# A change to a kernel

A Trainium2 kernel in Tile. Each change is traced through the code before it is run; then its result is given, and at the end why.

## The inputs

From the reference program:

~~~python
D_MODEL = 1024
BATCH = 1
SEQ = 512
DEPTH = 1
DEC_BATCH = 8
DEC_SEQ = 1
PAST_LEN = 4096
PAGE_SIZE = 128
HEAD_SIZE = 64
N_HEADS = D_MODEL // HEAD_SIZE
DECAY_LORA = 64
ICLR_LORA = 64
GATE_LORA = 128
CONV_WIDTH = 3
D_FF = ((8 * D_MODEL // 3 + 127) // 128) * 128
PLE_DIM = 256
SHIFT_COLS = 3 * D_MODEL + DECAY_LORA + ICLR_LORA + GATE_LORA
CONV_COLS = 3 * D_MODEL
GATE_COLS = 2 * D_MODEL
IN_COLS = SHIFT_COLS + CONV_COLS + GATE_COLS
RMS_EPS = 1e-6
GN_EPS = 64e-5
NORM_EPS = 1e-12
kernel_name = "rwkv7_shortconv_gated_hybrid_step"
_drawn_inputs = setup_inputs
def setup_inputs(seed: int = 0) -> dict:
    key = jax.random.key(seed)
    ks = iter(jax.random.split(key, 48))
    f32 = jnp.float32
    nrm = lambda shape, scale: jax.random.normal(next(ks), shape, f32) * scale
    gain = lambda shape: 1.0 + 0.05 * jax.random.normal(next(ks), shape, f32)
    L, D = DEPTH, D_MODEL
    return {
        "x_prompt": nrm((BATCH, SEQ, D), 1.0),
        "x_sample": nrm((DEC_BATCH, DEC_SEQ, D), 1.0),
        "p_prompt": nrm((DEPTH, BATCH, SEQ, PLE_DIM), 1.0),
        "p_sample": nrm((DEPTH, DEC_BATCH, DEC_SEQ, PLE_DIM), 1.0),
        "state_wkv": nrm((L, DEC_BATCH, N_HEADS, HEAD_SIZE, HEAD_SIZE), 0.1),
        "state_shift": nrm((L, DEC_BATCH, SHIFT_COLS), 1.0),
        "state_conv": nrm((L, DEC_BATCH, CONV_WIDTH - 1, D), 0.5),
        "norm_ffn1": gain((L, D)),
        "w_ffn1_gate": nrm((L, D, D_FF), D ** -0.5),
        "w_ffn1_up": nrm((L, D, D_FF), D ** -0.5),
        "w_ffn1_down": nrm((L, D_FF, D), D_FF ** -0.5),
        "norm_mix": gain((L, D)),
        "w_in": nrm((L, D, IN_COLS), D ** -0.5),
        "mu_shift": jax.random.uniform(next(ks), (L, SHIFT_COLS), f32),
        "w_decay_up": nrm((L, DECAY_LORA, D), DECAY_LORA ** -0.5),
        "decay_bias": nrm((L, D), 0.5),
        "w_iclr_up": nrm((L, ICLR_LORA, D), ICLR_LORA ** -0.5),
        "iclr_bias": nrm((L, D), 0.1),
        "w_gate_up": nrm((L, GATE_LORA, D), GATE_LORA ** -0.5),
        "k_k": 0.85 + nrm((L, D), 0.05),
        "k_a": gain((L, D)),
        "r_k": nrm((L, N_HEADS, HEAD_SIZE), 0.1),
        "gn_w": gain((L, D)),
        "gn_b": nrm((L, D), 0.02),
        "conv_w": nrm((L, CONV_WIDTH, D), CONV_WIDTH ** -0.5),
        "w_out": nrm((L, D, D), D ** -0.5),
        "norm_ffn2": gain((L, D)),
        "w_ffn2_gate": nrm((L, D, D_FF), D ** -0.5),
        "w_ffn2_up": nrm((L, D, D_FF), D ** -0.5),
        "w_ffn2_down": nrm((L, D_FF, D), D_FF ** -0.5),
        "norm_ple": gain((L, D)),
        "w_ple_gate": nrm((L, D, D), D ** -0.5),
        "w_ple_proj": nrm((L, PLE_DIM, D), PLE_DIM ** -0.5),
        "norm_final": gain((D,)),
    }
def setup_inputs(seed=0):
    import zlib
    import numpy as np
    out = dict(_drawn_inputs(seed))
    spreads = {}
    factors = {'k_k': 81.296, 'gn_w': 4.448, 'gn_b': 8.0, 'norm_ffn2': 3.294, 'norm_ple': 148.627}
    for name, (base, spread) in spreads.items():
        noise = np.random.default_rng([zlib.crc32(name.encode()), seed]).standard_normal(out[name].shape)
        drawn = base * np.exp(spread * noise) if base else spread * noise
        out[name] = __import__('jax').numpy.asarray(drawn.astype(out[name].dtype))
    for name, factor in factors.items():
        out[name] = (out[name] * factor).astype(out[name].dtype)
    return out
~~~

## The kernel

This version passes the check below. Parts that the changes do not touch are left out, as marked.

~~~python
import math
import numpy as np
import concourse.bass as bass
import concourse.tile as tile
from concourse import mybir
F32 = mybir.dt.float32
F32R = mybir.dt.float32r
I32 = mybir.dt.int32
AF = mybir.ActivationFunctionType
ALU = mybir.AluOpType
AX = mybir.AxisListType
P = 128
D = 1024
NT = 8
T = 512
B = 8
N = T + B
HN = N // 2
DFF = 2816
NF = DFF // P
FH = NF // 2
H = 16
C = 32
NC = T // C
NZ = 26
KAPPA = math.exp(-0.5)
_VECS = [
# ... lines 28 to 31 left out
_VOFF = {}
# ... lines 33 to 36 left out
NV = _o
def rsqrt(eng, pool, x, y):
    a = pool.tile([P, 16], F32, tag="nwt", name="nwt", bufs=2)[:x.shape[0], :x.shape[1]]
    eng.tensor_scalar(y.bitcast(I32), x.bitcast(I32), 1, None, ALU.logical_shift_right)
    eng.tensor_scalar(y.bitcast(I32), y.bitcast(I32), -1, 0x5F3759DF, ALU.mult, ALU.add)
    for _ in range(3):
        eng.scalar_tensor_tensor(a, y, -0.5, y, ALU.mult, ALU.mult)
        eng.tensor_tensor(a, a, x, ALU.mult)
        eng.scalar_tensor_tensor(y, a, 1.5, y, ALU.add, ALU.mult)
def hybrid_step(tc, I, O):
    nc = tc.nc
    from contextlib import ExitStack
    with ExitStack() as top:
        gp = top.enter_context(tc.tile_pool(name="gp", bufs=1))
        wp = top.enter_context(tc.tile_pool(name="wp", bufs=3))
        pp = top.enter_context(tc.tile_pool(name="pp", bufs=1, space=bass.MemoryType.PSUM))
        dp = top.enter_context(tc.tile_pool(name="dp", bufs=1, space=bass.MemoryType.DRAM))
        X = [gp.tile([P, N], F32, tag=f"x{m}", name=f"x{m}") for m in range(NT)]
        vec = gp.tile([P, NV], F32, name="vec")
        cst = gp.tile([P, 2, P], F32, name="cst")
        nc.sync.dma_start(vec, I["vec"])
        nc.sync.dma_start(X[0], I["xT"][0])
        ident, pmask = cst[:, 0, :], cst[:, 1, :]
        def V(name, i=0):
            o, _ = _VOFF[name]
            return vec[:, o + i:o + i + 1]
        def VV(name):
            o, w = _VOFF[name]
            return vec[:, o:o + w]
        def mmps(name):
            return pp.tile([P, 512], F32, tag="mm", name=name, bufs=3)
        def mwps(name):
            return pp.tile([P, 512], F32, tag="mw", name=name, bufs=2)
        turn = [0]
        def fps(name):
            tag, bufs = (("mm", 3), ("mm", 3), ("mm", 3), ("xy", 2), ("xy", 2), ("us", 1))[turn[0] % 6]
            turn[0] += 1
            return pp.tile([P, 512], F32, tag=tag, name=name, bufs=bufs)
        def wload(src, nk, pool=wp, w=8):
            raw = pool.tile([P, w, P], F32, tag="raw", name="raw", bufs=2)
            nc.sync.dma_start(raw[:, :nk, :], src)
            return raw
        def wsplit(raw, nk, lo_eng, pool=wp, w=8):
            hi = pool.tile([P, w, P], F32R, tag="hi", name="hi", bufs=2)
            lo = pool.tile([P, w, P], F32R, tag="lo", name="lo", bufs=2)
            nc.scalar.activation(hi[:, :nk, :], raw[:, :nk, :], AF.Identity)
            lo_eng.tensor_tensor(lo[:, :nk, :], raw[:, :nk, :], hi[:, :nk, :].bitcast(F32), ALU.subtract)
            return hi, lo, nk
        def wprep(src, nk, lo_eng, pool=wp, w=8):
            return wsplit(wload(src, nk, pool, w), nk, lo_eng, pool, w)
        def mm3(ps, w, k, wk, x, cs, first, last):
            hi, lo, _ = w
            nc.tensor.matmul(ps[:, :HN], lhsT=hi[:, wk, :], rhs=x[k][0][:, cs], start=first, stop=False)
            nc.tensor.matmul(ps[:, :HN], lhsT=hi[:, wk, :], rhs=x[k][1][:, cs], start=False, stop=False)
            nc.tensor.matmul(ps[:, :HN], lhsT=lo[:, wk, :], rhs=x[k][0][:, cs], start=False, stop=last)
        HALF = (slice(0, HN), slice(HN, N))
        ALL = slice(0, N)
        def mm(w, x, name, consume, k0=0, k_outer=False):
            nk = w[2]
            ps = [None, None]
            kj = [(k, j) for k in range(nk) for j in range(2)] if k_outer else [(k, j) for j in range(2) for k in range(nk)]
            for k, j in kj:
                if k == 0:
                    ps[j] = fps(f"{name}_{j}")
                mm3(ps[j], w, k, k + k0, x, HALF[j], k == 0, k == nk - 1)
                if k == nk - 1:
                    consume(ps[j][:, :HN], HALF[j])
        def run(jobs, lag=2):
# ... lines 105 to 110 left out
                def later(ps, cs, consume=consume, n=0 if "s" in flags else lag):
                    queue.append((consume, ps, cs))
                    while len(queue) > n:
                        f, a, b = queue.pop(0)
                        f(a, b)
                mm(cur, x, "big", later, k_outer="k" in flags)
            for f, a, b in queue:
                f(a, b)
        def split(pool, k, src, cs, l_eng, scale=1.0):
            h, l = pool[k]
            nc.scalar.activation(h[:, cs], src[:, cs], AF.Identity, scale=scale)
            if isinstance(scale, float):
                l_eng.tensor_tensor(l[:, cs], src[:, cs], h[:, cs].bitcast(F32), ALU.subtract)
            else:
                l_eng.scalar_tensor_tensor(l[:, cs], src[:, cs], scale, h[:, cs].bitcast(F32), ALU.mult, ALU.subtract)
        def pair(pool, k):
            return (pool.tile([P, N], F32R, tag=f"xh{k}", name=f"xh{k}"),
                    pool.tile([P, N], F32R, tag=f"xl{k}", name=f"xl{k}"))
        GT = 87
        GROUPS = (0, GT, HN - GT)
        class Norm:
            def __init__(self, pool, eng=nc.vector):
                self.pool, self.eng = pool, eng
                self.ss = pool.tile([P, N], F32, tag="nss", name="nss")
                self.R = pool.tile([P, N], F32, tag="nR", name="nR")
                self.rs = [None, None]
            def add(self, m, cs=ALL):
                if m == 0:
                    sq = self.ss
                elif cs.start == 0:
                    sq = self.sq = self.pool.tile([P, N], F32, tag="nsq", name="nsq", bufs=2)
                else:
                    sq = self.sq
                nc.scalar.activation(sq[:, cs], X[m][:, cs], AF.Square)
                if m:
                    self.eng.tensor_tensor(self.ss[:, cs], self.ss[:, cs], sq[:, cs], ALU.add)
            def rstd(self):
                for j, cs in enumerate(HALF):
                    ps = mwps("nsum")
                    nc.tensor.matmul(ps[:, :HN], lhsT=V("one").broadcast_to([P, P]), rhs=self.ss[:, cs], start=True, stop=True)
                    nc.scalar.activation(self.R[:, cs], ps[:, :HN], AF.Sqrt, bias=V("eps", 0), scale=1.0 / D)
                    nc.vector.reciprocal(self.R[:, cs], self.R[:, cs])
                return self.R
            def sums(self, j, after=None):
                ps = mwps("nsum")
                self.rs[j] = rs = gp.tile([P, 3], F32, tag="nrs", name="nrs", bufs=2)
                for i, g in enumerate(GROUPS):
                    nc.tensor.matmul(ps[:GT, i:i + 1], lhsT=self.ss[:, j * HN + g:j * HN + g + GT],
                                     rhs=V("one"), start=True, stop=True)
                got = nc.scalar.activation(rs[:GT], ps[:GT, 0:3], AF.Sqrt, bias=V("eps", 0)[:GT], scale=1.0 / D)
                if after is not None:
                    tc.add_manual_dep(got.ins, after.ins.name, mybir.DependencyInfo(
                        mybir.DependencyClass.NoSync, mybir.DependencyReason.DATA), reason="order")
                nc.vector.reciprocal(rs[:GT], rs[:GT])
            def spread(self, j):
                ps = mwps("nR")
                for i, g in enumerate(GROUPS):
                    nc.tensor.matmul(ps[:, g:g + GT], lhsT=self.rs[j][:GT, i:i + 1].broadcast_to([GT, P]),
                                     rhs=ident[:GT, :GT], start=True, stop=True)
                nc.scalar.activation(self.R[:, HALF[j]], ps[:, :HN], AF.Identity)
        def ffn(fp, wg, wu, wd, XS, R, htile, post):
            def prep(src, nk):
                return lambda: wprep(src, nk, nc.vector, fp, FH)
            jobs, rr, keep = [], [], {}
            def on_g(ps, cs):
                if not rr:
                    rr.append(R())
                if cs.start == 0:
                    keep["t"] = fp.tile([P, N], F32, tag="t1", name="t1", bufs=2)
                t1 = keep["t"]
                nc.vector.tensor_tensor(t1[:, cs], ps, rr[0][:, cs], ALU.mult)
                if cs.start:
                    keep["s"] = s = fp.tile([P, N], F32, tag="s", name="s", bufs=2)
                    nc.scalar.activation(s, t1, AF.Silu)
            for half in range(2):
                hs = []
                def on_u(ps, cs, hs=hs):
                    if cs.start == 0:
                        keep["u"] = fp.tile([P, N], F32, tag="u1", name="u1", bufs=2)
                    u1 = keep["u"]
                    nc.vector.tensor_tensor(u1[:, cs], ps, rr[0][:, cs], ALU.mult)
                    if cs.start:
                        nc.vector.tensor_tensor(u1, u1, keep["s"], ALU.mult)
                        hh, hl = htile(len(hs))
                        nc.scalar.activation(hh, u1, AF.Identity)
                        nc.gpsimd.tensor_tensor(hl, u1, hh[:].bitcast(F32), ALU.subtract)
                        hs.append((hh, hl))
                def on_d(ps, cs, m, half=half):
                    nc.vector.scalar_tensor_tensor(X[m][:, cs], ps, 0.5, X[m][:, cs], ALU.mult, ALU.add)
                    if half == 1 and m == NT - 1:
                        post(m, cs)
                    elif half == 1 and cs.start:
                        post(m, ALL)
# ... lines 204 to 210 left out
        ppd = dp.tile([NT, P, N], F32, name="ppd")
        with tc.tile_pool(name="f1", bufs=1) as fp:
            def h1(i):
                return (fp.tile([P, N], F32R, tag="hh", name="hh", bufs=13),
                        fp.tile([P, N], F32R, tag="hl", name="hl", bufs=13))
            warm = fp.tile([P, 1], F32, name="warm")
            nc.gpsimd.memset(warm, 0.0)
            nc.scalar.activation(warm, warm, AF.Identity)
            raw = fp.tile([P, FH, P], F32, tag="raw", name="raw", bufs=2)
            hi = fp.tile([P, FH, P], F32R, tag="hi", name="hi", bufs=2)
            lo = fp.tile([P, FH, P], F32R, tag="lo", name="lo", bufs=2)
# ... lines 222 to 227 left out
            XS = [pair(gp, m) for m in range(NT)]
# ... lines 229 to 248 left out
            for k in range(2):
                t = fp.tile([P, N], F32, tag="u1", name="pt", bufs=2)
# ... lines 251 to 253 left out
            def ple_proj():
                for m in range(NT):
                    w = (pw[m // 4][0], pw[m // 4][1], 2)
                    t = fp.tile([P, N], F32, tag="po", name="po", bufs=2)
                    for j, cs in enumerate(HALF):
                        ps = fps("pp")
                        for k in range(2):
                            mm3(ps, w, k, 2 * (m % 4) + k, px, cs, k == 0, k == 1)
                        nc.scalar.activation(t[:, cs], ps[:, :HN], AF.Identity)
                        if j == 1:
                            nc.sync.dma_start(ppd[m], t)
                        yield
            fill = ple_proj()
            def filler(n):
                for _ in range(n):
                    next(fill, None)
            HS = [pair(gp, m) for m in range(NT)]
# ... lines 271 to 276 left out
            for j, cs in enumerate(HALF):
                for m in range(NT):
                    t = fp.tile([P, HN], F32, tag="hx", name="hx", bufs=3)
# ... lines 280 to 288 left out
        xd = dp.tile([NT, P, N], F32, name="xd")
        YM = []
        for m in range(NT):
            nc.sync.dma_start(xd[m], X[m])
            YM.append(gp.tile([P, N], F32, tag=f"x{m}", name=f"ym{m}"))
        with tc.tile_pool(name="mx", bufs=1) as mp:
            YS = []
            def ysplit(m):
                YS.append(pair(gp, m))
                split(YS, m, YM[m], ALL, nc.vector)
                X[m] = gp.tile([P, N], F32, tag=f"x{m}", name=f"x{m}")
                nc.sync.dma_start(X[m], xd[m])
            def wo_part():
                w = [wprep(I["wo"][m], NT, nc.vector) for m in range(2)]
                ps = [[mmps("wo"), mmps("wo")], [mmps("wo"), pp.tile([P, 512], F32, tag="xy", name="wo", bufs=2)]]
                for k in range(NT):
                    yield ("ys", k)
                    for i in range(2):
                        for j, cs in enumerate(HALF):
                            mm3(ps[i][j], w[i], k, k, YS, cs, k == 0, k == NT - 1)
                    yield 1.3, 0.0
                out.append(ps)
# ... lines 311 to 313 left out
        with tc.tile_pool(name="f2", bufs=1) as fp:
            def h2(i):
                if i < NT:
                    return (gp.tile([P, N], F32R, tag=f"xh{i}", name="hh"),
                            gp.tile([P, N], F32R, tag=f"xl{i}", name="hl"))
                return (fp.tile([P, N], F32R, tag="hh", name="hh", bufs=4),
                        fp.tile([P, N], F32R, tag="hl", name="hl", bufs=4))
            nrm = Norm(fp)
            XS, XS2 = [pair(fp, m) for m in range(NT)], []
            def on_o(ps, cs, m):
                nc.vector.tensor_tensor(X[m][:, cs], X[m][:, cs], ps, ALU.add)
                split(XS, m, X[m], cs, nc.vector, V("g_ffn2", m))
                if m == NT - 1:
                    nrm.add(m, cs)
                elif cs.start:
                    nrm.add(m)
            def post(m, cs):
                if cs.start == 0:
                    XS2.append(pair(fp, m))
                split(XS2, m, X[m], cs, nc.vector, V("g_ple", m))
                nrm2.add(m, cs)
            def prep(src):
                return lambda: wprep(src, NT, nc.vector, fp, FH)
            keep, rr = {}, []
            def on_p(ps, cs, m):
                if not rr:
                    rr.append(nrm2.rstd())
                if cs.start == 0:
                    keep["t"] = fp.tile([P, N], F32, tag="t1", name="t1", bufs=2)
                    keep["s"] = fp.tile([P, N], F32, tag="s", name="s", bufs=2)
                    keep["q"] = fp.tile([P, N], F32, tag="u1", name="pq", bufs=2)
# ... lines 345 to 353 left out
            for m in range(2):
                for j, cs in enumerate(HALF):
                    on_o(out[0][m][j][:, :HN], cs, m)
            jobs = [(prep(I["wo"][m]), YS, lambda ps, cs, m=m: on_o(ps, cs, m), "s" if m == NT - 1 else "")
# ... lines 358 to 364 left out
            o = fp.tile([P, NT, N], F32, name="fo")
            POOL = (1, 3, 5)
# ... lines 367 to 371 left out
            nrm3.spread(1)
            for j, cs in enumerate(HALF):
                for m in range(NT):
                    if m in POOL:
# ... lines 376 to 381 left out
def mix(tc, nc, mp, pp, dp, low0, wprep, mwps, mmps, V, VV, I, O, HS, YM, ysplit, wo_part, ident, pmask):
    hh, hl = [a for a, _ in HS], [b for _, b in HS]
    v1, act, pool = nc.vector, nc.scalar, nc.gpsimd
    sft = mp.tile([P, NZ, B], F32, name="sft")
    cst8 = mp.tile([P, NT, 2, B], F32, tag="a", name="cst8")
    smask = mp.tile([P, T], F32, name="smask")
    nc.sync.dma_start(sft, I["sft"])
    nc.sync.dma_start(cst8, I["cv0"])
    nc.sync.dma_start(smask, I["smask"])
    nsh = mp.tile([P, NZ, B + 1], F32, name="nsh")
    omm = mp.tile([P, NZ], F32, name="omm")
    hka = mp.tile([P, 4, NT], F32, name="hka")
    v1.tensor_scalar(omm, VV("mu"), -1.0, 1.0, ALU.mult, ALU.add)
    v1.tensor_scalar(hka[:, 0, :], VV("k_a"), 0.5, None, ALU.mult)
    v1.tensor_scalar(hka[:, 1, :], VV("k_a"), -0.5, 1.0, ALU.mult, ALU.add)
    v1.tensor_scalar(hka[:, 2, :], VV("db"), 0.5, None, ALU.mult)
    v1.tensor_scalar(hka[:, 3, :], VV("ib"), 0.5, None, ALU.mult)
    v1.tensor_tensor(sft, sft, VV("mu").unsqueeze(2).broadcast_to([P, NZ, B]), ALU.mult)
    csum = mp.tile([P, NT, B], F32, name="csum")
    ctmp = mp.tile([P, NT, B], F32, tag="sg", name="ctmp")
# ... lines 402 to 404 left out
    ncv = mp.tile([P, NT, 2 + 2 * B], F32, name="ncv")
    v1.tensor_copy(ncv[:, :, 2:2 + B], cst8[:, :, 1, :])
    smp = mp.tile([P, 6, NT, B], F32, name="smp")
    bonS = mp.tile([P, NT, B], F32, name="bonS")
    gS = mp.tile([P, NT, B], F32, name="gS")
    HP = (slice(0, 64), slice(64, 128))
    HALF = (slice(0, HN), slice(HN, N))
    def tt(name, bufs=1, w=N):
        return mp.tile([P, w], F32, tag=name, name=name, bufs=bufs)
    def wide(name, shape, bufs=2):
        return mp.tile([P] + shape, F32, tag=name, name=name, bufs=bufs)
    def c3(ap):
        return ap.rearrange("p (c t) -> p c t", t=C)
    def fl(ap):
        return ap.rearrange("p s t -> p (s t)")
    def product(src, consume):
        if src is None:
            for j, cs in enumerate(HALF):
                consume(j, low0[j][:, :HN], cs)
            return
        hi, lo, nk = wprep(src, NT, v1)
        yield 0.0, 0.0
        for j, cs in enumerate(HALF):
            ps = mmps("big")
            for k in range(nk):
                nc.tensor.matmul(ps[:, :HN], lhsT=hi[:, k, :], rhs=hh[k][:, cs], start=k == 0, stop=False)
                nc.tensor.matmul(ps[:, :HN], lhsT=hi[:, k, :], rhs=hl[k][:, cs], start=False, stop=False)
                nc.tensor.matmul(ps[:, :HN], lhsT=lo[:, k, :], rhs=hh[k][:, cs], start=False, stop=k == nk - 1)
                if k == nk - 1:
                    consume(j, ps[:, :HN], cs)
                yield 0.333, 0.0
    def zshift(i, z):
        sh = tt("mp", 1, N + 1)
        pool.memset(sh[:, 0:1], 0.0)
        def consume(j, ps, cs):
            act.activation(sh[:, cs.start + 1:cs.stop + 1], ps, AF.Identity, scale=V("mu", i))
            if j == 1:
                act.activation(nsh[:, i, :], ps[:, HN - B - 1:], AF.Identity)
                v1.tensor_copy(sh[:, T:N], sft[:, i, :])
            v1.scalar_tensor_tensor(z[:, cs], ps, omm[:, i:i + 1], sh[:, cs], ALU.mult, ALU.add)
        return product(None if i == 24 else I["win"][i], consume)
    zz, done = {}, {}
    def rkv(p):
        st = [tt("r", 2), tt("k", 2), tt("v", 2)]
        zz[p] = st
        for q in (1, 0, 2):
            yield from zshift(8 * q + p, st[q])
            done[("rkv"[q], p)] = 0.0
    lora = [mp.tile([P, N], F32R, name=f"lora{i}") for i in range(2)]
    sgd = [mp.tile([P, N], F32R, name=f"sgd{i}") for i in range(2)]
    def lowrank(i):
        z = tt("gt")
        yield from zshift(24 + i, z)
        if i == 0:
            wdi_load(0)
            act.activation(z[0:64], z[0:64], AF.Tanh)
            parts(z, *lora)
        else:
            act.activation(z, z, AF.Tanh, scale=0.5)
            v1.tensor_scalar(z, z, 0.5, 0.5, ALU.mult, ALU.add)
            parts(z, *sgd)
# ... lines 466 to 468 left out
        def on_c(j, ps, cs):
            act.activation(cc[:, cs], ps, AF.Identity)
# ... lines 471 to 474 left out
        def on_u(j, ps, cs):
            v1.tensor_tensor(cu[:, cs.start + 2:cs.stop + 2], cc[:, cs], ps, ALU.mult)
            if j == 1:
                pool.tensor_copy(ncv[:, p, 0:2], cu[:, T:T + 2])
                pool.tensor_copy(ncv[:, p, 2 + B:], cu[:, T + 2:])
                act.activation(y, cu[:, 2:], AF.Identity, scale=V("cw2", p))
                v1.scalar_tensor_tensor(y[:, :T], cu[:, 1:T + 1], V("cw1", p), y[:, :T], ALU.mult, ALU.add)
                v1.scalar_tensor_tensor(y[:, :T], cu[:, 0:T], V("cw0", p), y[:, :T], ALU.mult, ALU.add)
                v1.tensor_tensor(y[:, T:], y[:, T:], csum[:, p, :], ALU.add)
        yield from product(I["win"][42 + p], on_u)
        def on_b(j, ps, cs):
            v1.scalar_tensor_tensor(y[:, cs], y[:, cs], 0.5, ps, ALU.mult, ALU.mult)
        yield from product(I["win"][26 + p], on_b)
        th = tt("gt")
        def on_g(j, ps, cs):
            act.activation(th[:, cs], ps, AF.Tanh, scale=0.5)
            if j == 0:
                first.setdefault(p, "conv")
            if first[p] == "conv":
                v1.scalar_tensor_tensor(YM[p][:, cs], th[:, cs], 1.0, y[:, cs], ALU.add, ALU.mult)
            else:
                v1.scalar_tensor_tensor(y[:, cs], th[:, cs], 1.0, y[:, cs], ALU.add, ALU.mult)
                ts = slice(cs.start, min(cs.stop, T))
                pool.tensor_tensor(YM[p][:, ts], YM[p][:, ts], y[:, ts], ALU.add)
                if j == 1:
                    pool.tensor_copy(YM[p][:, T:], y[:, T:])
# ... lines 501 to 504 left out
        def on_g(j, ps, cs):
            act.activation(th[:, cs], ps, AF.Tanh, scale=0.5)
            ts = slice(cs.start, min(cs.stop, T))
            if j == 0:
                first.setdefault(p, "gate")
            if first[p] == "gate":
                v1.scalar_tensor_tensor(YM[p][:, ts], th[:, ts], 1.0, y1s[p][:, ts], ALU.add, ALU.mult)
            else:
                v1.scalar_tensor_tensor(th[:, ts], th[:, ts], 1.0, y1s[p][:, ts], ALU.add, ALU.mult)
                pool.tensor_tensor(YM[p][:, ts], YM[p][:, ts], th[:, ts], ALU.add)
            if j == 1:
                v1.scalar_tensor_tensor(gS[:, p, :], th[:, T:], 1.0, gS[:, p, :], ALU.add, ALU.mult)
        yield from product(I["win"][50 + p], on_g)
    mid, both = {}, {}
    st_out = {}
    GT = 104
    GROUPS = (slice(0, 4 * GT), slice(4 * GT, N))
    def parts(src, hi, lo):
        act.activation(hi, src, AF.Identity)
        pool.tensor_tensor(lo, src, hi.bitcast(F32), ALU.subtract)
        return hi, lo
    def t2(name, w=N, tags=(None, None)):
        return [mp.tile([P, w], F32R, tag=t or name + x, name=name + x) for x, t in zip("hl", tags)]
    def small(w, x, cs, name, rows=slice(0, P)):
        ps = mwps(name)
        terms = [(w[0], x[0]), (w[0], x[1])] + [(y, x[0]) for y in w[1:]]
        for i, (a, b) in enumerate(terms):
            nc.tensor.matmul(ps[:, :HN], lhsT=a[rows], rhs=b[rows, cs], start=i == 0, stop=i == len(terms) - 1)
        return ps[:, :HN]
    blkr = mp.tile([P, P], F32R, name="blkr")
# ... lines 535 to 539 left out
    def wdi_load(p):
        raw = tt("wdi", 1, P)
        nc.sync.dma_start(raw, I["wdi"][:, p * P:(p + 1) * P])
        ups[p] = parts(raw, *t2("wd", P))
    def stage(p):
# ... lines 545 to 548 left out
        for cs in HALF:
            ps, ps2 = (small(wdi, lora, cs, x, rows) for x, rows in zip(("dec", "icl"), HP))
            act.activation(sg[:, cs], ps, AF.Tanh, bias=hka[:, 2, p:p + 1], scale=0.5)
            act.activation(a[:, cs], ps2, AF.Tanh, bias=hka[:, 3, p:p + 1], scale=0.5)
# ... lines 553 to 558 left out
        eL = mp.tile([P, NC, C + 1], F32, tag="eL", name="eL")
        BK = mp.tile([P, NC, 2, C], F32, tag="BK", name="BK")
        ei = BK[:, :, 1, :]
        pool.memset(eL[:, :, 0:1], 1.0)
        act.activation(eL[:, :, 1:], c3(cum), AF.Exp, scale=-KAPPA)
# ... lines 564 to 568 left out
        ps = mwps("kn")
        for i in range(5):
            nc.tensor.matmul(ps[:GT, 2 * i:2 * i + 2], lhsT=kn[:, i * GT:i * GT + GT], rhs=heads, start=True, stop=True)
        rs = mp.tile([P, 10], F32, tag="rs", name="rs", bufs=2)
        yield 0.5, 0.5
        rx = mp.tile([P, 10], F32, tag="rx", name="rx", bufs=2)
        v1.tensor_scalar(rx[:GT], ps[:GT, 0:10], 1e-24, None, ALU.max)
        rsqrt(v1, mp, rx[:GT], rs[:GT])
        yield 0.0, 2.0
        if p > 3:
            yield ("fin", p - 4) if p % 2 else ("gate", p - 3)
        yield ("r", p)
        if p % 2 == 0:
            both[p // 2] = [wide(n, [NC, 2, 64]) for n in ("AR", "UV")]
        ar, uv = both[p // 2]
        AR, UV = ar[:, :, p % 2, :].rearrange("p c (s t) -> p c s t", s=2), uv[:, :, p % 2, :]
        W = wide("W", [NC, 128], 4)
        lam = mp.tile([P, NC], F32, tag="lam", name="lam", bufs=4)
        v1.tensor_copy(lam, eL[:, :, C])
        v1.tensor_tensor(AR[:, :, 1, :], c3(r[:, :T]), eL[:, :, 1:], ALU.mult)
        kk = kn
        kps = [mwps("kn") for _ in GROUPS]
        for cs, ps in zip(GROUPS, kps):
            for g in range(cs.start, cs.stop, GT):
                i = g // GT
                for h, hp in enumerate(HP):
                    nc.tensor.matmul(ps[hp, g - cs.start:g - cs.start + GT], rhs=ident[:GT, :GT], start=True, stop=True,
                                     lhsT=rs[:GT, 2 * i + h:2 * i + h + 1].broadcast_to([GT, 64]))
        for cs, ps in zip(GROUPS, kps):
            v1.scalar_tensor_tensor(kk[:, cs], k[:, cs], V("k_k", p), ps[:, :cs.stop - cs.start], ALU.mult, ALU.mult)
        yield 1.0, 1.0
        v1.scalar_tensor_tensor(AR[:, :, 0, :], c3(kk[:, :T]), -1.0, eL[:, :, 0:C], ALU.mult, ALU.mult)
        yield 0.0, 1.5
        v1.scalar_tensor_tensor(a, a, 1.0, kk, ALU.add, ALU.mult)
        yield 0.0, 1.0
        v1.scalar_tensor_tensor(BK[:, :, 0, :], c3(a[:, :T]), 0.5, ei, ALU.mult, ALU.mult)
        v1.tensor_tensor(ei, c3(km[:, :T]), ei, ALU.mult)
        yield 0.0, 1.0
        sps = [mwps("sc") for _ in range(2)]
        for c0, ps in zip(range(0, NC, 8), sps):
            for c in range(c0, c0 + 8):
                o = (c - c0) * 64
                for hp in HP:
                    nc.tensor.matmul(ps[hp, o:o + 64], lhsT=fl(BK[hp, c]), rhs=ar[hp, c, p % 2, :], start=True, stop=True)
        for c0, ps in zip(range(0, NC, 8), sps):
            v1.tensor_tensor(W[:, c0:c0 + 8, 0:64], ps.rearrange("p (c x) -> p c x", x=64),
                             pmask[:, 0:64].unsqueeze(1).broadcast_to([P, 8, 64]), ALU.mult)
        yield 2.8, 1.2
        dm = dp.tile([2, NC, C, CH], F32, tag="dm", name="dm", bufs=2)
# ... lines 618 to 620 left out
        for s in range(2):
            pool.tensor_tensor(BK[:, :, s, :], BK[:, :, s, :], eL[:, :, C:C + 1].broadcast_to([P, NC, C]), ALU.mult)
        yield ("v", p)
        for i, src in ((0, r), (2, km), (3, vv), (4, kk)):
            pool.tensor_copy(smp[:, i, p, :], src[:, T:])
        v1.tensor_scalar(smp[:, 5, p, :], a[:, T:], 0.5, None, ALU.mult)
        rk = tt("sg")
        v1.scalar_tensor_tensor(rk, r, V("r_k", p), km, ALU.mult, ALU.mult)
# ... lines 629 to 631 left out
        for cs, ps in [(cs, small((blkr,), rk, cs, "bon")) for cs in HALF]:
            v1.tensor_tensor(bon[:, cs], vv[:, cs], ps, ALU.mult)
        yield 0.5, 1.0
        pool.tensor_copy(bonS[:, p, :], bon[:, T:])
        v3 = c3(vv[:, :T])
        for h in range(2):
            for x in range(2):
                src = slice(64 * h + C * x, 64 * h + C * x + C)
                v1.transpose(UV[64 * h + C:64 * h + 64, :, C * x:C * x + C], v3[src])
                yield 0.0, 0.6
                for i in range(2):
                    v1.transpose(W[64 * h + C * i:64 * h + C * i + C, :, 64 + C * x:64 + C * x + C], BK[src, :, i, :])
                    yield 0.0, 0.6
        mid[p] = (W, lam, bon, dm)
    F4 = mp.tile([P, 8, C], F32, name="F4")
    Nz = mp.tile([P, NC, C], F32, name="Nz")
    pool.memset(F4, 0.0)
    pool.memset(Nz, 0.0)
    CH = C // 2
    UP = (slice(0, C), slice(64, 64 + C))
    def view(x, off, *dims):
        return bass.AP(x.tensor, x.offset + off, [x.ap[0]] + [list(d) for d in dims])
    def invert(p):
        W, lam, bon, dm = mid.pop(p)
        df = dp.tile([2, NC, C, C], F32, tag="df", name="df", bufs=2)
        Mr = mp.tile([P, C, CH], F32, tag="Mr", name="Mr")
        for g in range(4):
            nc.sync.dma_start(Mr[32 * g:32 * g + 32], dm.rearrange("h c j t -> (h c) j t"))
        for h in range(2):
            nc.sync.dma_start(Nz[64 * h:64 * h + CH, :, CH:], W[64 * h:64 * h + CH, :, CH:C])
        yield 0.0, 3.0
        ft = mp.tile([P, 2, 4, CH], F32, tag="ft", name="ft")
        FB, MB = 4 * C + CH, CH * CH
        for g in range(4):
            gsl = slice(32 * g, 32 * g + 32)
            v1.tensor_copy(view(F4[gsl], 0, (FB, 2), (C, 4), (1, CH)), view(Mr[gsl], g, (MB, 2), (4, 4), (CH, CH)))
        yield 0.0, 1.0
# ... lines 669 to 678 left out
        for g in range(4):
            nc.sync.dma_start(df.rearrange("h c (q g) t -> g (h c) q t", g=4)[g], F4[32 * g:32 * g + 32])
        for h, up in enumerate(UP):
            nc.sync.dma_start(W[up, :, 0:C], df[h].rearrange("c j t -> j c t"))
        yield 0.0, 6.0
        banks = []
        for c0 in range(0, NC, 8):
            ps = mwps("ft")
            for i in range(4):
                for odd in range(2):
                    for up in UP:
                        c = c0 + 2 * i + odd
                        qd = slice(up.start + C * odd, up.stop + C * odd)
                        nc.tensor.matmul(ps[qd, i * 128:i * 128 + 96], lhsT=W[up, c, 0:C], rhs=W[up, c, C:],
                                         start=i == 0, stop=False, skip_group_check=True)
                        nc.tensor.matmul(ps[qd, i * 128 + 96:(i + 1) * 128], lhsT=Nz[up, c, :], rhs=W[up, c, 0:C],
                                         start=False, stop=False, skip_group_check=True)
            banks.append(ps)
        yield 2.0, 0.8
        for c0, ps in zip(range(0, NC, 8), banks):
            GM = mp.tile([P, 4, 128], F32, tag="Mr", name="GM")
            act.activation(fl(GM), ps, AF.Identity)
            yield 0.0, 0.8
            for i in range(4):
                for odd in range(2):
                    for up in UP:
                        qd = slice(up.start + C * odd, up.stop + C * odd)
                        nc.tensor.matmul(ps[qd, i * 128:i * 128 + 96], lhsT=GM[qd, i, 96:], rhs=GM[qd, i, 0:96],
                                         start=False, stop=True, skip_group_check=True)
            for odd in range(2):
                for up in UP:
                    act.activation(W[up, c0 + odd:c0 + 8:2, C:], ps[up.start + C * odd:up.stop + C * odd].rearrange(
                        "p (c x) -> p c x", x=128)[:, :, 0:96], AF.Identity)
            yield 0.6, 0.8
        st_out[p] = (W, lam, bon)
    def scan(q):
        AR, UV = both[q]
        W, lam, _ = zip(st_out[2 * q], st_out[2 * q + 1])
        Y = AR
        S, prev = mp.tile([P, 2, 64], F32, tag="S", name="S", bufs=3), None
        pool.memset(S, 0.0)
        def at(ps, rows, e):
            return ps[rows, 64 * e:64 * e + 64]
        def cols(ps, rows):
            return ps[rows, 0:128].rearrange("p (e x) -> p e x", e=2)
        def y_part(c, xy):
            for e in range(2):
                for hp in HP:
                    nc.tensor.matmul(at(xy, slice(hp.start + C, hp.stop), e), lhsT=W[e][hp, c, C:64],
                                     rhs=UV[hp, c, e, :], start=False, stop=True, skip_group_check=True)
        def y_out(c, xy):
            if c % 2 == 0:
                act.activation(Y[:, c // 2], cols(xy, slice(0, P)), AF.Identity)
            else:
                for hp in HP:
                    act.activation(Y[hp.start:hp.start + C, c // 2], cols(xy, slice(hp.start + C, hp.stop)), AF.Identity)
        for c in range(NC):
            xy = pp.tile([P, 512], F32, tag="xy", name="xy", bufs=2)
            for e in range(2):
                for hp in HP:
                    nc.tensor.matmul(at(xy, hp, e), lhsT=AR[hp, c, e, :], rhs=S[hp, e, :], start=e == 0, stop=False,
                                     skip_group_check=True)
            for e in range(2):
                for h in range(2):
                    up, kp = slice(64 * h, 64 * h + C), slice(64 * h + C, 64 * h + 64)
                    nc.tensor.matmul(at(xy, up, e), lhsT=W[e][kp, c, 0:C], rhs=UV[kp, c, e, :], start=False, stop=True,
                                     skip_group_check=True)
            for up in (slice(0, C), slice(64, 64 + C)):
                v1.tensor_copy(UV[up, c], cols(xy, up))
            if c:
                y_part(c - 1, prev)
                y_out(c - 1, prev)
            prev = xy
            yield 0.76, 0.8
            ds = pp.tile([P, 512], F32, tag="us", name="ds")
            for e in range(2):
                for hp in HP:
                    nc.tensor.matmul(at(ds, hp, e), lhsT=W[e][hp, c, 64:], rhs=UV[hp, c, e, :], start=True, stop=True)
            S1 = mp.tile([P, 2, 64], F32, tag="S", name="S", bufs=3)
            for e in range(2):
                v1.scalar_tensor_tensor(S1[:, e, :], S[:, e, :], lam[e][:, c:c + 1], at(ds, slice(0, P), e),
                                        ALU.mult, ALU.add)
            S = S1
            yield 0.32, 0.8
        y_part(NC - 1, prev)
        y_out(NC - 1, prev)
        nc.sync.dma_start(O["wkvp"][2 * q:2 * q + 2].rearrange("q p v -> p q v"), S)
        yield 0.2, 0.5
    def fin(p):
# ... lines 768 to 771 left out
        NH = NC // 2
        Y = both[p // 2][0][:, :NH, p % 2, :]
        st = mp.tile([P, NH], F32, tag="st", name="st")
        y1 = both[p // 2][0][:, NH:].rearrange("p c e v -> p (c e v)")[:, p % 2 * T:p % 2 * T + T]
        y2 = y1.rearrange("p (c v) -> p c v", v=64)
        b1 = st.unsqueeze(2).broadcast_to([P, NH, 64])
        v1.tensor_reduce(st, Y, AX.X, ALU.add)
        v1.tensor_scalar(st, st, 1.0 / 64, None, ALU.mult)
        yield 0.0, 1.0
        v1.tensor_tensor(Y, Y, b1, ALU.subtract)
# ... lines 782 to 789 left out
        yield 0.0, 1.0
        ps = mwps("yt")
        for c in range(NH):
            for hp in HP:
                nc.tensor.matmul(ps[hp, c * 64:(c + 1) * 64], lhsT=Y[hp, c, :], rhs=pmask[hp, 64:128],
                                 start=True, stop=True)
        act.activation(y1, ps, AF.Identity, scale=V("gn_w", p), bias=V("gn_b", p))
        pool.tensor_tensor(y1, y1, bon[:, :T], ALU.add)
        yield 1.4, 2.3
        for j, (cs, ps) in enumerate([(cs, small(gup, sgd, cs, "gu")) for cs in HALF]):
            ts = slice(cs.start, min(cs.stop, T))
            v1.scalar_tensor_tensor(y1[:, ts], y1[:, ts], 0.5, ps[:, :ts.stop - ts.start], ALU.mult, ALU.mult)
            if j == 1:
# ... lines 803 to 805 left out
    def sample():
        sdr = dp.tile([6, B, D], F32, name="sdr")
        for i in range(6):
            sg = mp.tile([B, 2, 512], F32, tag="BK", name="stg")
            for q in range(2):
                ps = mwps("st")
                for x in range(4):
                    nc.tensor.transpose(ps[0:B, x * P:(x + 1) * P], smp[:, i, 4 * q + x, :], ident)
                act.activation(sg[:, q, :], ps[0:B, :], AF.Identity)
                yield 0.43, 0.5
            nc.sync.dma_start(sdr[i], sg.rearrange("b q x -> b (q x)"))
        sv = mp.tile([P, 6, 64], F32, tag="km", name="sv")
        nc.sync.dma_start(sv, sdr.rearrange("i b (h k) -> (b h) i k", k=64))
        yield 0.0, 5.0
        ys = mp.tile([P, 64], F32, tag="eL", name="ys")
        VB = 8
        def kb(i):
            return sv[:, i:i + 1, :].broadcast_to([P, VB, 64])
        def vb(ap):
            return ap.unsqueeze(2).broadcast_to([P, VB, 64])
        for q in range(64 // VB):
            S = mp.tile([P, VB, 64], F32, tag="a" if q % 2 else "kn", name="sS")
            t = mp.tile([P, VB, 64], F32, tag="sg" if q % 2 else "mp", name="sT")
            sa = mp.tile([P, VB], F32, tag="sa", name="sa", bufs=2)
            vs = slice(q * VB, (q + 1) * VB)
            nc.sync.dma_start(S, I["wkv"][:, vs, :])
            v1.tensor_tensor(t, S, kb(4), ALU.mult)
# ... lines 833 to 844 left out
        sm = mp.tile([P, 2], F32, name="sm")
        sq = mp.tile([P, 64], F32, name="sq")
        v1.tensor_reduce(sm[:, 0:1], ys, AX.X, ALU.add)
        v1.tensor_scalar(sm[:, 0:1], sm[:, 0:1], 1.0 / 64, None, ALU.mult)
        v1.tensor_scalar(ys, ys, sm[:, 0:1], None, ALU.subtract)
        act.activation(sq, ys, AF.Square)
# ... lines 851 to 854 left out
        ydr = dp.tile([B, D], F32, name="ydr")
        nc.sync.dma_start(ydr.rearrange("b (h k) -> (b h) k", k=64), ys)
        yb = mp.tile([B, D], F32, tag="BK", name="yb")
        nc.sync.dma_start(yb, ydr)
        yield 0.0, 6.0
        ps = mwps("ysT")
        for p in range(NT):
            nc.tensor.transpose(ps[:, p * B:(p + 1) * B], yb[:, p * P:(p + 1) * P], ident[0:B, 0:B])
        yS = mp.tile([P, NT, B], F32, tag="ft", name="yS")
        def bc(n):
            return VV(n).unsqueeze(2).broadcast_to([P, NT, B])
# ... lines 866 to 871 left out
    def ys(m):
        v1.tensor_tensor(gS[:, m, :], gS[:, m, :], yS_out[0][:, m, :], ALU.mult)
        v1.tensor_tensor(YM[m][:, T:], YM[m][:, T:], gS[:, m, :], ALU.add)
        ysplit(m)
        yield 0.0, 0.7
    LAG = 1.2
    WIN, DENSE, LIGHT = 8.0, 5500, 0.3
# ... lines 879 to 885 left out
    def needs(kind, p):
        return {"stage": [("k", p)],
                "invert": [("stage", p)],
                "scan": [("invert", 2 * p), ("invert", 2 * p + 1)],
                "fin": [("scan", p // 2)] + [("gate", p - 2)] * (p > 1),
                "sample": [("stage", NT - 1)],
                "ys": [("gate", p), ("sample", 0)] + [(x, NT - 1) for x in ("rkv", "conv", "gate")],
                "wo": [("gate", NT - 1), ("conv", NT - 1)],
                "rkv": [("stage", p - 2)] * (p > 1),
                "gate": [("fin", p)]}.get(kind, [])
    def ok(key):
        return all(x in done for x in needs(*key))
# ... lines 898 to 907 left out
        for row, q in todo.items():
# ... lines 909 to 914 left out
        for row in (["big"] if thin and t > 4 else []) + list(todo):
# ... lines 916 to 939 left out
_OUTS = {
# ... lines 941 to 943 left out
def _constants():
    f = np.float32
    i = np.arange(P)
    ident = np.eye(P, dtype=f)
    blk = (i[:, None] // 64 == i[None, :] // 64).astype(f)
    s, j = (i // C) % 2, i % C
    pmask = np.where(s[None, :] == 0, j[:, None] < j[None, :], j[:, None] <= j[None, :]).astype(f)
    pmask[:, 64:] = (i[:, None] + 32) % 64 == i[None, :64]
    cst = np.stack([ident, pmask], 1)
    smask = np.tile((np.arange(T) % C != 0).astype(f), (P, 1))
    eps = np.tile(np.array([1e-6, 64e-5], f), (P, 1))
    return np.ascontiguousarray(cst), blk, smask, eps
def _tiles(w):
    k, m = w.shape
    return np.ascontiguousarray(w.reshape(k // P, P, m // P, P).transpose(2, 1, 0, 3))
# ... lines 959 to 982 left out
def _unpack(r):
    y = r["y"].reshape(D, N)
    wkvp = r["wkvp"].reshape(NT, 2, 64, 64).transpose(0, 1, 3, 2).reshape(1, 1, H, 64, 64)
    nsh = r["nsh"].transpose(1, 0, 2).reshape(NZ * P, B + 1)
    ncv = r["ncv"].transpose(1, 0, 2).reshape(D, 2 + 2 * B)
    ac = np.ascontiguousarray
    return (
        ac(y[:, :T].T).reshape(1, T, D), ac(y[:, T:].T).reshape(B, 1, D), ac(wkvp),
        ac(nsh[:, 0]).reshape(1, 1, -1), ac(ncv[:, 0:2].T).reshape(1, 1, 2, D),
        ac(r["wkvs"]).reshape(1, B, H, 64, 64), ac(nsh[:, 1:].T).reshape(1, B, -1),
        ac(ncv[:, 2:].reshape(D, 2, B).transpose(2, 1, 0)).reshape(1, B, 2, D),
    )
def _build():
    import concourse.bacc as bacc
    return bacc.Bacc("TRN2", target_bir_lowering=False, num_devices=1)
def _trace(nc, arrays):
    I = {k: nc.dram_tensor(f"in_{k}", a.shape, mybir.dt.from_np(a.dtype), kind="ExternalInput").ap()
         for k, a in arrays.items()}
    O = {k: nc.dram_tensor(f"out_{k}", s, F32, kind="ExternalOutput").ap() for k, s in _OUTS.items()}
    with tile.TileContext(nc) as tc:
        hybrid_step(tc, I, O)
def kernel(**inputs):
    from concourse.bass_utils import run_bass_kernel_spmd
    arrays = _pack(inputs)
    nc = _build()
    _trace(nc, arrays)
    r = run_bass_kernel_spmd(nc, [{f"in_{k}": a for k, a in arrays.items()}], core_ids=[0]).results[0]
    return _unpack({k: r[f"out_{k}"] for k in _OUTS})
~~~

## The check

Each version is built for the chip and then run in the instruction-level simulator with its race detector on. The run must end, and the outputs must be finite and agree with the reference within bounds. A version can fail by a data race, a semaphore race, a deadlock, NaN or inf, wrong values, a read of memory that it has not written, or a refusal by the build. The simulator fills memory that was never written with NaN and refuses most reads of bytes that still belong to an earlier tile. Tile gives a tile its slot at its first write; tiles of one tag take their slots in the order in which the code first writes them, while other ready work may be reordered; a deadlock over slots is found when the kernel is built. The race detector takes semaphore waits and drains, with what follows from them, as order. Queue order serves between TensorE's matmuls and transposes, except in the row-tile case below; on another engine it does not order a compute instruction's write after an earlier compute instruction's read, whatever the distance. It also counts as data races, when nothing orders them, two engines on one PSUM bank and 32-partition quadrant, reads included; two matmuls from different row tiles of one tiling mode into one bank and quadrant; and two Pool instructions in which different Q7 cores both read or both write the same 16 partitions, the cores being counted from each operand's start partition. A wait on an engine's compute instruction covers its earlier compute instructions. Most reads of SBUF or PSUM bytes last written under another tensor's name are refused, padding included.

## Change 1, to the kernel above

~~~diff
--- before.py
+++ after.py
@@ -388,6 +388,8 @@
     nc.sync.dma_start(sft, I["sft"])
     nc.sync.dma_start(cst8, I["cv0"])
     nc.sync.dma_start(smask, I["smask"])
+    for h in range(2):
+        v1.tensor_scalar(pmask[64 * h + C:64 * h + 64, C:64], pmask[64 * h + C:64 * h + 64, C:64], 0.5, None, ALU.mult)
     nsh = mp.tile([P, NZ, B + 1], F32, name="nsh")
     omm = mp.tile([P, NZ], F32, name="omm")
     hka = mp.tile([P, 4, NT], F32, name="hka")
@@ -580,6 +582,8 @@
         yield ("r", p)
         if p % 2 == 0:
             both[p // 2] = [wide(n, [NC, 2, 64]) for n in ("AR", "UV")]
+            for up in UP:
+                nc.sync.dma_start(both[p // 2][1][up].rearrange("p c e v -> p (c e v)"), zd)
         ar, uv = both[p // 2]
         AR, UV = ar[:, :, p % 2, :].rearrange("p c (s t) -> p c s t", s=2), uv[:, :, p % 2, :]
         W = wide("W", [NC, 128], 4)
@@ -608,8 +612,8 @@
         for c0, ps in zip(range(0, NC, 8), sps):
             for c in range(c0, c0 + 8):
                 o = (c - c0) * 64
-                for hp in HP:
-                    nc.tensor.matmul(ps[hp, o:o + 64], lhsT=fl(BK[hp, c]), rhs=ar[hp, c, p % 2, :], start=True, stop=True)
+                for h, hp in enumerate(HP):
+                    nc.tensor.matmul(ps[HP[h ^ p % 2], o:o + 64], lhsT=fl(BK[hp, c]), rhs=ar[hp, c, p % 2, :], start=True, stop=True)
         for c0, ps in zip(range(0, NC, 8), sps):
             v1.tensor_tensor(W[:, c0:c0 + 8, 0:64], ps.rearrange("p (c x) -> p c x", x=64),
                              pmask[:, 0:64].unsqueeze(1).broadcast_to([P, 8, 64]), ALU.mult)
@@ -635,18 +639,22 @@
         pool.tensor_copy(bonS[:, p, :], bon[:, T:])
         v3 = c3(vv[:, :T])
         for h in range(2):
+            to = 64 * (h ^ p % 2)
             for x in range(2):
                 src = slice(64 * h + C * x, 64 * h + C * x + C)
-                v1.transpose(UV[64 * h + C:64 * h + 64, :, C * x:C * x + C], v3[src])
+                v1.transpose(UV[to + C:to + 64, :, C * x:C * x + C], v3[src])
                 yield 0.0, 0.6
                 for i in range(2):
-                    v1.transpose(W[64 * h + C * i:64 * h + C * i + C, :, 64 + C * x:64 + C * x + C], BK[src, :, i, :])
+                    v1.transpose(W[to + C * i:to + C * i + C, :, 64 + C * x:64 + C * x + C], BK[src, :, i, :])
                     yield 0.0, 0.6
         mid[p] = (W, lam, bon, dm)
     F4 = mp.tile([P, 8, C], F32, name="F4")
     Nz = mp.tile([P, NC, C], F32, name="Nz")
     pool.memset(F4, 0.0)
     pool.memset(Nz, 0.0)
+    zd = dp.tile([C, NC * 128], F32, name="zd")
+    for i in range(NC * 128 // 512):
+        nc.sync.dma_start(zd[:, i * 512:(i + 1) * 512], Nz[0:C].rearrange("p c j -> p (c j)"))
     CH = C // 2
     UP = (slice(0, C), slice(64, 64 + C))
     def view(x, off, *dims):
@@ -719,13 +727,17 @@
         pool.memset(S, 0.0)
         def at(ps, rows, e):
             return ps[rows, 64 * e:64 * e + 64]
+        def behind(group):
+            for x in group[1:]:
+                tc.add_manual_dep(x.ins, group[0].ins.name, mybir.DependencyInfo(
+                    mybir.DependencyClass.NoSync, mybir.DependencyReason.DATA), reason="order")
         def cols(ps, rows):
             return ps[rows, 0:128].rearrange("p (e x) -> p e x", e=2)
         def y_part(c, xy):
             for e in range(2):
                 for hp in HP:
-                    nc.tensor.matmul(at(xy, slice(hp.start + C, hp.stop), e), lhsT=W[e][hp, c, C:64],
-                                     rhs=UV[hp, c, e, :], start=False, stop=True, skip_group_check=True)
+                    nc.tensor.matmul(at(xy, hp, e), lhsT=W[e][hp, c, 0:64], rhs=UV[hp, c, e, :], start=False, stop=True,
+                                     skip_group_check=True)
         def y_out(c, xy):
             if c % 2 == 0:
                 act.activation(Y[:, c // 2], cols(xy, slice(0, P)), AF.Identity)
@@ -734,14 +746,15 @@
                     act.activation(Y[hp.start:hp.start + C, c // 2], cols(xy, slice(hp.start + C, hp.stop)), AF.Identity)
         for c in range(NC):
             xy = pp.tile([P, 512], F32, tag="xy", name="xy", bufs=2)
+            group = []
+            for e in (1, 0):
+                for h, hp in enumerate(HP):
+                    group.append(nc.tensor.matmul(at(xy, HP[h ^ e], e), lhsT=AR[hp, c, e, :], rhs=S[hp, e, :], start=e == 1,
+                                                  stop=False, skip_group_check=True))
+            behind(group)
             for e in range(2):
                 for hp in HP:
-                    nc.tensor.matmul(at(xy, hp, e), lhsT=AR[hp, c, e, :], rhs=S[hp, e, :], start=e == 0, stop=False,
-                                     skip_group_check=True)
-            for e in range(2):
-                for h in range(2):
-                    up, kp = slice(64 * h, 64 * h + C), slice(64 * h + C, 64 * h + 64)
-                    nc.tensor.matmul(at(xy, up, e), lhsT=W[e][kp, c, 0:C], rhs=UV[kp, c, e, :], start=False, stop=True,
+                    nc.tensor.matmul(at(xy, hp, e), lhsT=W[e][hp, c, 0:64], rhs=UV[hp, c, e, :], start=False, stop=True,
                                      skip_group_check=True)
             for up in (slice(0, C), slice(64, 64 + C)):
                 v1.tensor_copy(UV[up, c], cols(xy, up))
@@ -751,9 +764,12 @@
             prev = xy
             yield 0.76, 0.8
             ds = pp.tile([P, 512], F32, tag="us", name="ds")
-            for e in range(2):
-                for hp in HP:
-                    nc.tensor.matmul(at(ds, hp, e), lhsT=W[e][hp, c, 64:], rhs=UV[hp, c, e, :], start=True, stop=True)
+            group = []
+            for h in (1, 0):
+                for e in range(2):
+                    group.append(nc.tensor.matmul(at(ds, HP[h ^ e], e), lhsT=W[e][HP[h], c, 64:], rhs=UV[HP[h], c, e, :],
+                                                  start=True, stop=True))
+            behind(group)
             S1 = mp.tile([P, 2, 64], F32, tag="S", name="S", bufs=3)
             for e in range(2):
                 v1.scalar_tensor_tensor(S1[:, e, :], S[:, e, :], lam[e][:, c:c + 1], at(ds, slice(0, P), e),
@@ -790,9 +806,9 @@
         yield 0.0, 1.0
         ps = mwps("yt")
         for c in range(NH):
-            for hp in HP:
-                nc.tensor.matmul(ps[hp, c * 64:(c + 1) * 64], lhsT=Y[hp, c, :], rhs=pmask[hp, 64:128],
-                                 start=True, stop=True)
+            for h, hp in enumerate(HP):
+                yp = HP[h ^ p % 2]
+                nc.tensor.matmul(ps[hp, c * 64:(c + 1) * 64], lhsT=Y[yp, c, :], rhs=pmask[yp, 64:128], start=True, stop=True)
         act.activation(y1, ps, AF.Identity, scale=V("gn_w", p), bias=V("gn_b", p))
         pool.tensor_tensor(y1, y1, bon[:, :T], ALU.add)
         yield 1.4, 2.3
~~~

### Trace

1. The hunks in order.
- a. `mix`: VectorE halves `pmask[64h+32:64h+64, 32:64]` in place, in SBUF tile `cst`.
- b. `stage`, even p: a DMA from the new DRAM tile `zd` into `UV` rows 0:32 and 64:96.
- c. The `sc` matmuls write PSUM partitions `HP[h ^ p % 2]`; the operands stay at `hp`.
- d. The `UV` and `W` transposes go to `to = 64 * (h ^ p % 2)`.
- e. `zd` [32, 2048] is filled by four DMAs from `Nz[0:C]`.
- f. `scan`: helper `behind`; `y_part` becomes a 64-row, 64-column matmul.
- g. The `xy` state group is reordered and swapped for e=1; the U matmul is widened to K=64, M=64.
- h. The `ds` group is reordered, with outputs at `HP[h ^ e]`.
- i. `fin`: the operands of `yt` come from `yp`.

2. Precedence: `h ^ p % 2` is `h ^ (p % 2)`. For even p nothing moves. For odd p head 0 goes to partitions 64:128 and head 1 to 0:64. All tile positions are 0 or 64, which are legal starts.

3. Hunks b and e. `zd` receives 2048/512 = 4 pieces. The source `Nz[0:32]` is 16×32 = 512 columns. The destination `UV[up]` is [32, 16·2·64 = 2048], which matches. Is `zd` zero? It is traced straight after `pool.memset(Nz, 0.0)`. The later write `Nz[64*h:64*h+CH, :, CH:]` in `invert` is a write after read that Tile tracks. `stage` is a generator that runs after `zd` and `UP` are bound, so both names resolve. The zeroing DMA comes before the U matmul's read of `UV[hp, c, e]`, so no unwritten rows are read.

4. Hunk a. The arithmetic of the widened matmuls, with W rows 0:32 = b and 32:64 = k, columns 0:32 = a and 32:64 = r:
- U matmul: `UV` rows 0:32 are still zero for chunk c. Output rows 0:32 receive W[k,a]·V. Rows 32:64 receive W[k,r]·V, which the mask has halved.
- `y_part` adds W[b,r]·U + W[k,r]·V to rows 32:64, so the two halves make one whole term.
- `y_part` also adds to rows 0:32 of `prev`. For even c, `y_out` copies them into `Y[:, c//2]`, and the odd chunk overwrites rows 0:32 of that slot. They are finite and discarded.

The values hold. The halved block is disjoint from `pmask[:, 64:128]` and from `ident`. The operand starts at partition 32 or 96 on VectorE, in place, single source.

5. Hunks c, d and i, layout for odd p. `W` and `UV` are swapped consistently. The mask pattern repeats every 64 partitions. `lam`, `AR`, `S` and `BK` stay unswapped. `v1.transpose` moves 32×32 blocks between quadrants; the targets 0, 32, 64 and 96 are all quadrant starts. The lines of `stage` that write `dm` and the group-norm variance of `fin` are left out.

6. Row tiles and banks. The check counts two matmuls from different row tiles of one tiling mode into one bank and quadrant as a race. The Trainium skill, page "PSUM — Partial Sum Buffer", says different row tiles may not reach one bank together and that software must synchronise them. Queue order does not serve across row tiles.
- `sc`, odd p: row tile 0 always writes partitions 64:128, and row tile 64 always writes 0:64. Each quadrant of the bank has a single row tile.
- `yt`, odd p: rows `yp` write partitions `hp`, fixed over all c. Again one row tile per quadrant.

Across different tiles in one `mw` slot, the reading engine's release stands between the uses.

7. Hunk g, one `xy` bank, chunk 0, in traced order (row tile → partitions, columns):
- e=1, h=0: rows 0:64 → 64:128, columns 64:128, start.
- e=1, h=1: rows 64:128 → 0:64, columns 64:128, start.
- e=0, h=0: rows 0:64 → 0:64, columns 0:64.
- e=0, h=1: rows 64:128 → 64:128, columns 0:64.

All four are K=64, M=64, so they share one tiling mode. Partitions 0:64 (quadrants 0 and 1) are written by the second matmul from row tile 64 and by the third from row tile 0. Partitions 64:128 are written by the first from row tile 0 and by the fourth from row tile 64. In the earlier code each partition half had a single row tile in this mode.

8. Does `behind(group)` close this? It records `DependencyClass.NoSync` edges from members 1 to 3 onto member 0 only. That fixes issue order and adds no semaphore wait. It also puts no edge between the second and third matmuls. Their inputs do not separate them either: the waits concern `AR` (VectorE), `S` (the Pool memset for c=0) and the slot release, and none is a wait on a TensorE instruction issued inside this group. Different columns do not help, because the conflict is per bank and quadrant. The pair is unordered on the first chunk of `scan(0)`.

9. The same crossing continues in the U matmuls. For e=1, hp=0:64, row tile 0 accumulates onto partitions 0:64, columns 64:128. Row tile 64 wrote those same bytes in the second matmul of the group. Chunks 8 and 15 have an identical pattern.

10. Written-bits of `xy`, in traced order. The two e=1 starts clear both halves, e=0 overwrites, and the later matmuls accumulate. The fourth follows the first by an edge. The third depends on the second only through traced order. If it ran first, it would land on stale bits or be cleared afterwards, which is a secondary risk of wrong values.

11. Hunk h, bank `us`:
- h=1, e=0: rows 64 → partitions 64:128, columns 0:64.
- h=1, e=1: rows 64 → partitions 0:64, columns 64:128.
- h=0, e=0: rows 0 → partitions 0:64.
- h=0, e=1: rows 0 → partitions 64:128.

The un-swap is right for `S1` and `lam`. With every matmul at start and nothing accumulating, the values are right. Both halves, however, are again hit by two row tiles with only NoSync edges between them, which is a second instance of the race.

12. Space: `zd` is 256 KiB of DRAM. There is no SBUF or PSUM growth and no new tag slot.

13. Weighing. The arithmetic, the zero fill and the head swap are consistent. The first certain fault is in `scan(0)`, chunk 0: matmuls from row tiles 0 and 64 in the 64×64 mode write the same quadrants of the `xy` bank with no semaphore between them. The `ds` group repeats it. The remaining doubt is whether the builder inserts its own wait or refuses the pattern, which the printed lines do not show. The forecast is a data race of the PSUM row-tile kind.

Verdict before the run: it fails with a data race (chance of passing: 14 in 100).

### Result

The version failed with a data race.

~~~text
PsumBankConflict: PSUM bank conflict (core 0): PE WRITE(xy_6434) and the earlier PE WRITE(xy_6434) both use PSUM bank 5, partitions 0-31, and nothing orders them: the earlier instruction is PE instruction #4501 and engine PE is only synchronized with PE instructions through #4459. PSUM collision: two Tensor Engine matmuls from different row tiles (stationary operands at SBUF partitions 64 and 0, tiling mode 64x64) write the same PSUM bank quadrant (partitions 0-63 and 0-63) without ordering. The PE array runs different row tiles of one tiling mode concurrently; on trn2 this is NRT error 1004 (PSUM_COLLISION) at 4 or more fp32 columns per matmul and silently wrong sums at 1-2 columns.
Prior Instruction I-6436 :  PE Matmult out=[dt.float32@xy_6434_set+64:[[512, 64], [1, 64]]] in=[dt.float32@S_6432_set+8256:[[128, 64], [1, 64]], dt.float32@AR_4764_set+131136:[[2048, 64], [1, 64]]] start_tensor_calc=True stop_tensor_calc=False tile_size=(64, 64) tile_position=(64, 0) 
Current Instruction I-6437 :  PE Matmult out=[dt.float32@xy_6434_set:[[512, 64], [1, 64]]] in=[dt.float32@S_6432_set:[[128, 64], [1, 64]], dt.float32@AR_4764_set:[[2048, 64], [1, 64]]] start_tensor_calc=False stop_tensor_calc=False tile_size=(64, 64) tile_position=(0, 0) 
~~~

## Trying a fix

Steps 7 and 8 found it: I-6436 (row tile 64) and I-6437 (row tile 0) write partitions 0-63 of bank 5. The crossed e=1 outputs need a wait that `NoSync` cannot give. Steps 9 and 11 show the same crossing, so the head swap must go.

~~~diff
--- before.py
+++ after.py
@@ -614,5 +614,5 @@
                 o = (c - c0) * 64
                 for h, hp in enumerate(HP):
-                    nc.tensor.matmul(ps[HP[h ^ p % 2], o:o + 64], lhsT=fl(BK[hp, c]), rhs=ar[hp, c, p % 2, :], start=True, stop=True)
+                    nc.tensor.matmul(ps[hp, o:o + 64], lhsT=fl(BK[hp, c]), rhs=ar[hp, c, p % 2, :], start=True, stop=True)
         for c0, ps in zip(range(0, NC, 8), sps):
             v1.tensor_tensor(W[:, c0:c0 + 8, 0:64], ps.rearrange("p (c x) -> p c x", x=64),
@@ -640,5 +640,5 @@
         v3 = c3(vv[:, :T])
         for h in range(2):
-            to = 64 * (h ^ p % 2)
+            to = 64 * h
             for x in range(2):
                 src = slice(64 * h + C * x, 64 * h + C * x + C)
@@ -748,7 +748,7 @@
             xy = pp.tile([P, 512], F32, tag="xy", name="xy", bufs=2)
             group = []
-            for e in (1, 0):
+            for e in range(2):
                 for h, hp in enumerate(HP):
-                    group.append(nc.tensor.matmul(at(xy, HP[h ^ e], e), lhsT=AR[hp, c, e, :], rhs=S[hp, e, :], start=e == 1,
+                    group.append(nc.tensor.matmul(at(xy, hp, e), lhsT=AR[hp, c, e, :], rhs=S[hp, e, :], start=e == 0,
                                                   stop=False, skip_group_check=True))
             behind(group)
@@ -768,5 +768,5 @@
             for h in (1, 0):
                 for e in range(2):
-                    group.append(nc.tensor.matmul(at(ds, HP[h ^ e], e), lhsT=W[e][HP[h], c, 64:], rhs=UV[HP[h], c, e, :],
+                    group.append(nc.tensor.matmul(at(ds, HP[h], e), lhsT=W[e][HP[h], c, 64:], rhs=UV[HP[h], c, e, :],
                                                   start=True, stop=True))
             behind(group)
@@ -808,5 +808,5 @@
         for c in range(NH):
             for h, hp in enumerate(HP):
-                yp = HP[h ^ p % 2]
+                yp = hp
                 nc.tensor.matmul(ps[hp, c * 64:(c + 1) * 64], lhsT=Y[yp, c, :], rhs=pmask[yp, 64:128], start=True, stop=True)
         act.activation(y1, ps, AF.Identity, scale=V("gn_w", p), bias=V("gn_b", p))
~~~

Each half of `xy` and `ds` then has one row tile in every matmul of `scan`, so queue order serves. All swap sites go together, keeping `W`, `UV`, `S` and `yt` aligned. The zero fill, the halved mask and both 64-row matmuls stay. Starting at e=0 again matches the order in which `S1` is written, and the starts are still traced first, so no clear should come late. No space is added. The remaining risk is a value fault in the widened products or the unprinted lines, hidden until now. Chance of passing: 87 in 100.

The patched version passed the check.

The run confirms that the crossing is gone and that the zero fill, the halved mask and the 64-row matmuls give values within bounds together; no hunk was tested alone, and the patched version was not run on a chip. The patch cures the fault by geometry. It gives up the head swap. The rule alone did not demand that: a semaphore wait between the crossed matmuls would also have met it, but this was not tried. The `behind(group)` edges stay and add issue order only; whether they are still needed was not tested.

## Why change 1 failed

The rule comes from the message and from the Trainium skill, page "PSUM — Partial Sum Buffer", which agree: different row tiles of one tiling mode must not write one bank and quadrant unsynchronised, and disjoint columns do not help. Before the change each half of `xy` and `ds` had a single row tile in the 64x64 mode, so queue order served. A chip would be harmed (not run): at 64 columns per matmul, that page gives error 1004.

The trace in hindsight. Steps 7 and 8 decided it, and both hold.

The result settles step 13's doubt: the build neither refused the pattern nor put a wait between the pair. The crossings of steps 9 and 11 were not reached, and the patched version has neither. A reliance on traced order like step 10's remains there: in rows 64:128 `behind` gives the e=1 matmul an edge onto `group[0]` but none onto the e=0 matmul that clears their bits. The kernel before the change had no added edge there either. The simulator showed no wrong values. Step 5's swap rested on left-out lines, and its values were never run to the end. Step 4's arithmetic stands in the patched version.

To carry over. When a change moves a matmul's output partitions away from its operands' partitions, list row tile against output quadrant for every matmul of that tiling mode into the bank. Two row tiles on one quadrant need a semaphore wait or a drain that orders them, directly or through other instructions. A `NoSync` edge supplies neither.
